# A change to a kernel

A Trainium2 kernel in raw Bass. Each change is traced through the code before it is run; then its result is given, and at the end why.

## The inputs

From the reference program:

~~~python
D_MODEL = 2048
BATCH = 1
SEQ = 256
DEPTH = 2
D_FOURIER = D_MODEL // 2
FOURIER_GROUPS = 8
FOURIER_GROUP_DIM = D_FOURIER // FOURIER_GROUPS
V_HEAD_DIM = 128
D_ATTN = D_MODEL // 2
N_HEADS = D_ATTN // V_HEAD_DIM
QK_NOPE_DIM = 128
QK_ROPE_DIM = 64
QK_HEAD_DIM = QK_NOPE_DIM + QK_ROPE_DIM
Q_LORA_RANK = D_MODEL // 4
KV_LORA_RANK = D_MODEL // 8
D_MIX = D_FOURIER + D_ATTN
IN_SPLITS = (D_FOURIER, D_FOURIER, Q_LORA_RANK, KV_LORA_RANK, QK_ROPE_DIM, D_ATTN)
D_IN = sum(IN_SPLITS)
ROPE_THETA = 10000.0
Q_BLOCK = 128
NORM_EPS = 1e-6
DEEPNORM_ALPHA = (2 * DEPTH) ** 0.25
DEEPNORM_BETA = (8 * DEPTH) ** -0.25
DEPTH_2 = 1
N_META = 16
POOL_WIDTH = D_MODEL // 2
POOL_WINDOWS = (2, 4, 8, 16)
N_POOL_GROUPS = len(POOL_WINDOWS)
POOL_GROUP_DIM = POOL_WIDTH // N_POOL_GROUPS
CONV_WIDTH = D_MODEL // 2
CONV_KERNEL = 31
D_FF = 4 * D_MODEL
IN_COLS = POOL_WIDTH + 2 * CONV_WIDTH + 2 * D_MODEL
RMS_EPS = 1e-6
LN_EPS = 1e-5
_drawn_inputs = setup_inputs
def setup_inputs(seed=0):
    out = dict(first_inputs(seed))
    for name, value in second_inputs(seed + 1).items():
        if name != "x":
            out[name + "_2"] = value
    return out
def setup_inputs(seed=0):
    import zlib
    import numpy as np
    out = dict(_drawn_inputs(seed))
    spreads = {}
    factors = {'b_ada': 6.314,
     'q_norm': 8.0,
     'w_q_b': 3.469,
     'kv_norm': 8.0,
     'b_dw_2': 3.34,
     'conv_ln_b_2': 6.497}
    for name, (base, spread) in spreads.items():
        noise = np.random.default_rng([zlib.crc32(name.encode()), seed]).standard_normal(out[name].shape)
        drawn = base * np.exp(spread * noise) if base else spread * noise
        out[name] = __import__('jax').numpy.asarray(drawn.astype(out[name].dtype))
    for name, factor in factors.items():
        out[name] = (out[name] * factor).astype(out[name].dtype)
    return out
~~~

## The kernel

This version passes the check below. Parts that the changes do not touch are left out, as marked.

~~~python
from contextlib import ExitStack, contextmanager
import numpy as np
import concourse.bass as bass
from concourse import mybir
F32 = mybir.dt.float32
F32R = mybir.dt.float32r
I32 = mybir.dt.int32
ALU = mybir.AluOpType
ACT = mybir.ActivationFunctionType
AX = mybir.AxisListType
P = 128
T = 256
META = 16
TM = T + META
D = 2048
KT = D // P
# ... lines 17 to 20 left out
QT = 512 // P
CT = 256 // P
LAT = QT + CT + 1
CONV = 1024 // P
TAPS = 31
WINDOWS = (2, 4, 8, 16)
FF_BLOCKS = 8192 // D
ALPHA = (2 * DEPTH) ** 0.25
SM_SCALE = 1.0 / float(np.sqrt(192.0))
CH = 16 * P
# ... lines 31 to 46 left out
CHUNKS = B2_FF + 2 * KT * FF_BLOCKS
ADA = 3 * DEPTH * KT
ADA0 = 2 * KT
VECTORS = (("c", KT), ("b_ada", 2 * DEPTH * KT), ("q_norm", DEPTH * QT), ("kv_norm", DEPTH * CT),
           ("g_pre_mix", KT), ("pool_scale", CONV),
           ("b_dw", CONV), ("conv_ln_g", CONV), ("conv_ln_b", CONV),
           ("g_pre_mlp", KT))
COL = {}
NV = 0
for _name, _n in VECTORS:
    COL[_name] = NV
    NV += _n
NC_ = 2 * P + 3
BLK = 512
CW_BANKS = (2, 3, 0, 1)
ROW_BANK = {2: 7, 3: 6, 4: 7}
LAT_ORDER = (4, 5, 0, 1, 2, 3)
PE_ADDS = tuple(L_FOUR + i for i in (6, 8, 9, 10, 11, 12, 13, 14, 15)) \
    + tuple(L_HEAD + i for i in (1, 3, 4, 5, 7, 8, 10, 11, 12, 14, 15)) \
    + tuple(L_OUT + i for i in (3, 6, 9, 11))
PE_BEFORE = {i: i - 2 for i in range(2, 21)} | {i: i - 1 for i in range(21, 24)}
W_ADDS = (0, 2, 4, 5, 7, 8, 10)
R_LNG, R_LNB, R_MIX, R_MLP = 0, DEPTH, 2 * DEPTH, 2 * DEPTH + 1
def slot_of(g):
    o = g % PER_LAYER
    return g % 2 if g >= B2_MIX else (o - (o > L_DFT)) % 2
AHEAD = 3
def gate_chunk(i, b):
    return B2_GATE + (2 * i if isinstance(i, int) and i < AHEAD else 4 * i) + b
def branch_chunk(i, b):
    return B2_GATE + (2 * AHEAD + 2 * i if isinstance(i, int) and i < AHEAD else 4 * i + 2) + b
def early_chunk(q, b):
# ... lines 79 to 81 left out
class Chain:
    def __init__(self, eng, sem):
        self.eng, self.sem, self.n, self.i, self.per = eng, sem, 0, None, 0
    def link(self, ins, lag=0):
        self.n += 1
        ins.then_inc(self.sem, 1)
        n = self.n - lag
        self.eng.wait_ge(self.sem, n if self.i is None else self.i * self.per + n)
# ... lines 90 to 97 left out
def build(nc, stream, ada0, ada, vectors, rows, taps, consts, positions, x, meta, out):
    with ExitStack() as ctx:
        def sb(name, cols, dt=F32):
            return ctx.enter_context(nc.sbuf_tensor(name, [P, cols], dt))
        def sem(name):
            return ctx.enter_context(nc.semaphore(name))
# ... lines 104 to 107 left out
        X = sb("X", 2 * D)
        grow = sb("grow", D)
        a_hi = sb("a_hi", KT * TM, F32R)
        a_lo = sb("a_lo", KT * TM, F32R)
# ... lines 112 to 133 left out
        scratch = nc.dram_tensor("row_scratch", (4, D), F32, kind="Internal").ap()
        row_parts = row[0:P:32, :]
        turned_row = zs[0:KT, 0:P]
        ps = ctx.enter_context(nc.psum_tensor("ps", [P, 8 * 512], F32))
        def bank(b, a=0, n=T):
# ... lines 139 to 143 left out
        def xt(t, j, n=BLK):
            return X[:, t * D + j * BLK:t * D + j * BLK + n]
# ... lines 146 to 154 left out
        def turned_tile(n, k):
            return bank(turn_banks(n, k // 4)[k % 4 // 2], k % 2 * T)
# ... lines 157 to 189 left out
        def v(name, i, n=1):
            return vec[:, bass.ds(COL[name] + i, n)]
# ... lines 192 to 196 left out
        lng, lnb = area[:, 0:D], area[:, D:2 * D]
# ... lines 198 to 211 left out
        def a_tile(t, k, lo=META, n=T):
            return t[:, bass.ds(k * TM + lo, n)]
# ... lines 214 to 220 left out
        col_ps, col_in = sem("col_ps"), sem("col_in")
        ada_landed = [sem("ada_landed0"), sem("ada_landed1")]
        ada_rowed = [sem("ada_rowed0"), sem("ada_rowed1")]
        ada_step, ada_pe, ada_rows = sem("ada_step"), sem("ada_pe"), sem("ada_rows")
        ada_summed = sem("ada_summed")
        mod_ready = sem("mod_ready")
        vec_in = sem("vec_in")
        x_in = sem("x_in")
        small, con_in = sem("small"), sem("con_in")
        ones_set, c_tanh, c_ready = sem("ones_set"), sem("c_tanh"), sem("c_ready")
        quarter_set = sem("quarter_set")
        rope_arg, rope_sin = sem("rope_arg"), sem("rope_sin")
        dve = sem("dve")
# ... lines 234 to 239 stand in the diff
        x_cent, x_sum, x_mean, b_sum = sem("x_cent"), sem("x_sum"), sem("x_mean"), sem("b_sum")
        x_new, x_sq = sem("x_new"), sem("x_sq")
        lat_sq, lat_acc, lat_stat = sem("lat_sq"), sem("lat_acc"), sem("lat_stat")
        lat_y, lat_h, lat_l = sem("lat_y"), sem("lat_h"), sem("lat_l")
        cw_ps, cw_h, cw_l = sem("cw_ps"), sem("cw_h"), sem("cw_l")
        kr_rot, kr_sum, kr_h, kr_l = sem("kr_rot"), sem("kr_sum"), sem("kr_h"), sem("kr_l")
        u_h, u_l = sem("u_h"), sem("u_l")
        t_ps, t_h, t_l, yf_ps = sem("t_ps"), sem("t_h"), sem("t_l"), sem("yf_ps")
        z_tanh, z_ready = sem("z_tanh"), sem("z_ready")
        xn_h, xn_l, uk_h, uk_l = sem("xn_h"), sem("xn_l"), sem("uk_h"), sem("uk_l")
        y_mul, y_h, y_l = sem("y_mul"), sem("y_h"), sem("y_l")
        q_h, q_l, qr_rot = sem("q_h"), sem("q_l"), sem("qr_rot")
        v_h, v_l = sem("v_h"), sem("v_l")
# ... lines 253 to 255 left out
        m_sq, m_acc = sem("m_sq"), sem("m_acc")
        am_y, am_h, am_l = sem("am_y"), sem("am_h"), sem("am_l")
        cv_tanh, cv_in, cv_done = sem("cv_tanh"), sem("cv_in"), sem("cv_done")
        pl_in, pl_sum, pl_h, pl_l = sem("pl_in"), sem("pl_sum"), sem("pl_h"), sem("pl_l")
        gp_h, gp_l = sem("gp_h"), sem("gp_l")
        cm_sum = sem("cm_sum")
        cm_pre, cm_fold, cn_r = sem("cm_pre"), sem("cm_fold"), sem("cn_r")
        cm_ps, cm_cent, cm_sq, cm_acc = sem("cm_ps"), sem("cm_cent"), sem("cm_sq"), sem("cm_acc")
        cn_y, cn_tanh, cn_mul, cn_h, cn_l = (sem(n) for n in ("cn_y", "cn_tanh", "cn_mul", "cn_h", "cn_l"))
        gt_tanh, gt_done = sem("gt_tanh"), sem("gt_done")
        mm_h, mm_l = sem("mm_h"), sem("mm_l")
        wo_out, wo_sq, h_new, h_sq = (sem(n) for n in ("wo_out", "wo_sq", "h_new", "h_sq"))
        f_relu, f_sq, f_hi, f_lo, f_acc = (sem(n) for n in ("f_relu", "f_sq", "f_hi", "f_lo", "f_acc"))
        f_osq, f_mul = sem("f_osq"), sem("f_mul")
# ... lines 270 to 276 stand in the diff
        @block.sync
        def _(sp):
            sp.dma_start(vec[:, :], vectors).then_inc(vec_in, 16)
            sp.dma_start(con[:, :], consts).then_inc(con_in, 16)
            sp.dma_start(pos, positions).then_inc(small, 16)
            sp.dma_start(mt, meta).then_inc(small, 16)
            sp.dma_start(X[:, :].rearrange("p (t d) -> p t d", t=2), x.rearrange("(t p) d -> p t d", p=P))\
                .then_inc(x_in, 16)
            for c in range(3):
                sp.dma_start(ada0_slot(c), ada0[c]).then_inc(ada0_landed[c], 16)
            def load(g, par, waits):
                if waits and isinstance(g, int):
                    if g >= RAW:
                        sp.wait_ge(lo_ready, 2 * g - 2 * RAW + 2)
                    sp.wait_ge(landed[par], 8 * (g - par))
                elif waits:
# ... lines 293 to 325 left out
            for q in range(4):
                sp.wait_ge(y_out, 2 * q + 2)
                t, h = q // 2, q % 2
                sp.dma_start(out[t * P:(t + 1) * P, h * D // 2:(h + 1) * D // 2], xt(t, 2 * h, D // 2)).then_inc(stored, 16)
            sp.wait_ge(stored, 4 * 16)
        @block.gpsimd
        def _(pool):
# ... lines 333 to 362 left out
            for par, r in enumerate((R_LNG, R_LNB)):
# ... lines 364 to 376 left out
            for par, r in enumerate((R_LNG + 1, R_LNB + 1)):
# ... lines 378 to 390 left out
        def _(pe):
# ... lines 392 to 398 left out
            def a_ops(k):
                return a_tile(a_hi, k), a_tile(a_lo, k)
            def am_ops(k):
                return a_tile(a_hi, k, 0, TM), a_tile(a_lo, k, 0, TM)
# ... lines 403 to 417 left out
            def turn_token(n, q, t):
                for i in range(4):
                    if n < 3:
                        src = staged_buf(q)[:, t * BLK + i * P:t * BLK + (i + 1) * P]
                    else:
                        src = X[:, t * D + (4 * q + i) * P:t * D + (4 * q + i + 1) * P]
                    o = pe.transpose(turned_bank(n, q, i, t), src, ident)
                return o
            def turn_tokens(n, q):
                if n == 0 and q >= 2:
                    pe.wait_ge(xn_l, q - 1)
                if n == 1 and q >= 2:
                    pe.wait_ge(fm_y, KT + (4, 12)[q - 2])
                if n >= 2 and q >= 2:
                    pe.wait_ge(ln_lo, 8 * n + 2 * (q - 1))
                for t in range(2):
                    if n == 3:
                        pe.wait_ge(h_new, 4 * t + q + 1)
                    elif n == 0 or q >= 2:
# ... lines 437 to 439 left out
                    o = turn_token(n, q, t)
                o.then_inc(tr_ps, 1)
            def turn_first(n):
                for t in range(2):
                    for q in range(2):
                        if n == 3:
                            pe.wait_ge(h_new, 4 * t + q + 1)
                        else:
                            pe.wait_ge(staged, 8 * n + 2 * t + q + 1)
                        o = turn_token(n, q, t)
                        if t:
                            o.then_inc(tr_ps, 1)
            def piece(l, q, b, kk):
# ... lines 453 to 458 stand in the diff
                    o = mm3(early_ps(b, m), (w_hi[:, at:at + P], w_lo[:, at:at + P]), a_ops(k),
                            k == 0 and m % 2 == 0, k == KT - 1, True)
                if kk == 3:
                    o.then_inc(weights_used, 1)
            def pieces(l, q, b, kks=range(4)):
                for kk in kks:
                    piece(l, q, b, kk)
            def fourier_weights(l, js):
                g = l * PER_LAYER + L_FMIX
                for j in js:
                    if j < 2:
                        half(g, j)
                    elif j == 2:
# ... lines 472 to 475 left out
                            True, True)
                    o.then_inc(weights_used if j == 3 else cw_ps, 1)
            def last_quarter(l):
                pieces(l, 3, 0)
                pieces(l, 3, 1)
                if l:
                    pe.wait_ge(fm_y, 2 * KT)
                else:
                    pe.wait_ge(col_in, 4)
                half(l * PER_LAYER + L_FMIX, 1)
                fourier_weights(l, range(4))
                pieces(l, 3, 2)
            def two_chunks(g, outs, ops, n, q, cs=range(2)):
                for c in cs:
# ... lines 490 to 496 stand in the diff
                        o.then_inc(weights_used, 1)
            def first_two(g, outs, ops, n):
                turn_first(n)
                two_chunks(g, outs, ops, n, 0)
                turn_tokens(n, 2)
                two_chunks(g, outs, ops, n, 1)
                turn_tokens(n, 3)
                two_chunks(g, outs, ops, n, 2, (0,))
                two_chunks(g, outs, ops, n, 3, (0,))
                two_chunks(g, outs, ops, n, 2, (1,))
                two_chunks(g, outs, ops, n, 3, (1,))
            def token_chunk(g, par, q, banks, ops, second_free=None):
                def products(t, kks):
# ... lines 510 to 523 left out
            def last_chunk(g, par, q, t, banks, ops, of_y):
                spares = (y_hi, y_lo) if of_y else (a_hi, a_lo)
# ... lines 526 to 535 left out
                elif q == 3:
# ... lines 537 to 540 left out
            def a_tok(k, t):
                at = k * TM + META + t * P
                return a_hi[:, at:at + P], a_lo[:, at:at + P]
# ... lines 544 to 611 left out
            for l in range(DEPTH):
                G = l * PER_LAYER
                if l:
                    turn_first(1)
                    for q in range(3):
# ... lines 617 to 620 left out
                        if q == 0:
                            pe.wait_ge(fm_y, KT + 8)
# ... lines 623 to 890 left out
            for t, qs in enumerate(((0, 1, 2, 3), (0, 2, 1, 3))):
# ... lines 892 to 897 left out
            def down(f, first, last):
# ... lines 899 to 905 left out
                if last:
                    pe.wait_ge(f_acc, 8 * f + 4)
                    for t, qs in enumerate(((0, 1, 2, 3), (0, 2, 1, 3))):
# ... lines 909 to 927 left out
        def _(ac):
# ... lines 929 to 938 left out
            def last_split(g, q, of_y, used):
# ... lines 940 to 944 left out
                for h in range(2):
                    at = (g + q) % RAW * CH + h * HALF
                    ac.copy(spare(y_hi if of_y else a_hi, q // 2, 4 * h, 4, of_y), tiles(raw[:, at:at + HALF], 4))\
# ... lines 948 to 952 left out
            def root(name, t, eps, n=1, scale=1.0):
                ac.wait_ge(tok_var, TOK[name] + 1)
                if n == 2:
                    of = ln[:, 48:52].rearrange("p (t k) -> p t k", k=2)[:, :, 1]
                    ac.activation(ln[:, 52:54], of, ACT.Sqrt, bias=eps, scale=scale).then_inc(tok_std, 1)
                else:
                    ac.activation(rstd_(t), var(t), ACT.Sqrt, bias=eps, scale=scale).then_inc(tok_std, 1)
            def modulated(n, q):
                if n == 0:
                    if q >= 2:
                        ac.wait_ge(ln_lo, 2 * q - 2)
                else:
                    ac.wait_ge(tr_ps, 4 * n + q + 1)
                for i in range(4):
                    m = 4 * q + i
                    of = turned_tile(n, m) if n else xn(y_hi, q, i, 1).bitcast(F32)
                    ac.activation(staged_buf(q)[:, i * T:(i + 1) * T], of, ACT.Identity,
                                  scale=mod[:, (2 * n + 1) * KT + m:(2 * n + 1) * KT + m + 1],
                                  bias=mod[:, 2 * n * KT + m:2 * n * KT + m + 1]).then_inc(fm_y, 1)
            def scaled(n, q, gain):
                ac.wait_ge(tr_ps, 4 * n + q + 1)
                for m in range(4 * q, 4 * q + 4):
                    ac.activation(a_tile(a_hi, m), turned_tile(n, m), ACT.Copy, scale=v(gain, m)).then_inc(fm_hi, 1)
            ac.wait_ge(vec_in, 16)
            ac.activation(csil[:, 0:KT], v("c", 0, KT), ACT.Tanh, scale=0.5).then_inc(c_tanh, 1)
            def take_row(r):
                ac.wait_ge(ada0_used, 4 * r + 4)
                if r:
                    ac.wait_ge(col_ps, r)
                ac.copy(row[:, :], bank(2, 0, 512)).then_inc(row_in, 1)
            def take_turned(q):
                ac.wait_ge(tr_ps, q + 1)
                ac.copy(xn(y_hi, q), bank(turn_banks(0, q)[0], 0, 4 * T)).then_inc(xn_h, 1)
            ac.wait_ge(rope_arg, 1)
            ac.activation(rope[:, :], zs[:, :], ACT.Sin).then_inc(rope_sin, 1)
            root("pre0", 0, 1e-6, 2)
            take_turned(0)
            take_row(0)
# ... lines 991 to 995 left out
            ac.copy(a_hi[:, :].rearrange("p (k t) -> p k t", k=KT)[:, :, 0:META],
# ... lines 997 to 1009 left out
            for l in range(DEPTH):
# ... lines 1011 to 1040 left out
                def gate_tanh(of):
                    ac.activation(th[:, 0:T], of, ACT.Tanh, scale=0.5).then_inc(z_tanh, 1)
# ... lines 1043 to 1123 left out
                def head(h, first):
# ... lines 1125 to 1140 left out
                    ac.activation(th[:, 0:T], bank(2), ACT.Tanh, scale=0.5).then_inc(z_tanh, 1)
# ... lines 1142 to 1149 left out
                    for qt in range(2):
                        ac.activation(sc[:, qt * T:(qt + 1) * T], bank(5, qt * T), ACT.Exp,
                                      bias=stat[:, 2 + qt:3 + qt], scale=SM_SCALE,
# ... lines 1153 to 1178 left out
                def centred_sums(t):
                    for j in range(4):
                        ac.wait_ge(x_cent, 4 * t + j + 1)
                        if t:
                            ac.wait_ge(x_sq, j + 1)
# ... lines 1184 to 1186 left out
                                      accum_out=sums(t, j, 1)).then_inc(x_sum, 1)
                def squares(t):
                    if l == 0:
                        ac.wait_ge(x_mean, t + 1)
                    for j in range(4):
                        ac.wait_ge(x_new, 8 * l + 4 * t + j + 1)
                        if t and l:
                            ac.wait_ge(x_sq, 8 + j + 1)
                        ac.activation(ada_acc[:, j * BLK:(j + 1) * BLK], xt(t, j), ACT.Square,
                                      bias=0.0 if l else mean(t), accum_out=sums(t, j, 1)).then_inc(x_sq, 1)
                root(f"post{l}", 0, 1e-6)
                split(n, n % 2, slot_of(n), used=n - 3, halves=(0,))
                if l == 0:
# ... lines 1200 to 1210 stand in the diff
            for q in range(4):
                scaled(2, q, "g_pre_mix")
            def mix_tile(j, par, first):
                g, p0 = B2_MIX + MIX * j, B2_MIX + par
                ac.wait_ge(weights_used, g + 1)
                after(g, p0)
                ac.wait_ge(weights_used, g + 2)
                ac.activation(th[:, :], bank(1, 0, TM), ACT.Tanh, scale=0.5).then_inc(cv_tanh, 1)
                after(g + 1, p0 + 1)
                ac.wait_ge(weights_used, g + 3)
                if not first:
                    ac.wait_ge(pl_sum, j)
                ac.copy(pool_z, bank(2, 0, TM)).then_inc(pl_in, 1)
                after(g + 2, p0)
                for b in range(2):
                    ac.wait_ge(weights_used, g + 4 + b)
                    ac.activation(wide[:, bass.ds((2 * j + b) * T, T)], bank(3 + b), ACT.Tanh, scale=0.5)\
# ... lines 1228 to 1239 left out
            def pooled(ms):
                for m in ms:
                    ac.activation(y_hi[:, (CONV + m) * T:(CONV + m + 1) * T], grp_ps(m), ACT.Copy,
                                  scale=v("pool_scale", m)).then_inc(gp_h, 1)
# ... lines 1244 to 1249 left out
            def gate_b(i, b):
# ... lines 1251 to 1254 left out
                ac.activation(gate_buf(i, b), bank(3 + b), ACT.Tanh, scale=0.5).then_inc(gt_tanh, 1)
# ... lines 1256 to 1260 left out
            def gained(p):
                ac.wait_ge(cn_r, p + 1)
                for k in (2 * p, 2 * p + 1):
                    c = conv_out[:, k * T:(k + 1) * T]
                    ac.activation(c, c, ACT.Identity, scale=v("conv_ln_g", k), bias=v("conv_ln_b", k)).then_inc(cn_y, 1)
            def gain_tanh(p):
# ... lines 1267 to 1269 left out
                ac.activation(cn_buf(p), conv_out[:, 2 * p * T:(2 * p + 2) * T], ACT.Tanh, scale=0.5).then_inc(cn_tanh, 1)
            def conv_hi(p):
                ac.wait_ge(cn_mul, p + 1)
                ac.activation(y_hi[:, 2 * p * T:(2 * p + 2) * T], conv_out[:, 2 * p * T:(2 * p + 2) * T],
                              ACT.Copy, scale=0.5).then_inc(cn_h, 1)
# ... lines 1275 to 1310 left out
            for i in range(KT // 2):
# ... lines 1312 to 1316 left out
                to = a_hi[:, i * 2 * TM:(i + 1) * 2 * TM].rearrange("p (k t) -> p k t", k=2)[:, :, META:TM]
                ac.activation(to, wide[:, i * 2 * T:(i + 1) * 2 * T].rearrange("p (k t) -> p k t", k=2),
                              ACT.Copy, scale=0.5).then_inc(mm_h, 1)
# ... lines 1320 to 1340 left out
            root("wo", 0, 1e-6, scale=1.0 / D)
# ... lines 1342 to 1344 left out
            root("wob", 1, 1e-6, scale=1.0 / D)
            for q in range(4):
                scaled(3, q, "g_pre_mlp")
            def up(f, i, b, first):
# ... lines 1349 to 1353 left out
                elif b == 0:
# ... lines 1355 to 1378 left out
            def square_f(j, t):
# ... lines 1380 to 1382 left out
                ac.activation(sc[:, t * BLK:(t + 1) * BLK], wide[:, t * D + j * BLK:t * D + (j + 1) * BLK], ACT.Square,
                              accum_out=sums(t, j, 1)).then_inc(f_osq, 1)
            for b in range(2):
                up(0, 0, b, True)
                ac.activation(wide[:, b * D:(b + 1) * D], X[:, b * D:(b + 1) * D], ACT.Square,
# ... lines 1388 to 1403 left out
            root("out", 0, floor_(0), scale=1.0 / D)
            square_f(3, 1)
            root("outb", 1, floor_(1), scale=1.0 / D)
        @block.vector
        def _(ve):
            own = Chain(ve, dve)
            def split(g, slot, dft=False, halves=range(2)):
                n = HALF // 2 if dft else HALF
                for h in halves:
# ... lines 1413 to 1418 left out
                    ve.tensor_tensor(to, raw[:, bass.ds((g % RAW) * CH + h * n, n)], hi.bitcast(F32),
                                     ALU.subtract).then_inc(lo_ready, 1)
            def after(g, base):
                split(g + 2, slot_of(base + 2))
            def last_split(g, q, of_y):
# ... lines 1424 to 1426 left out
                for h in range(2):
                    ve.wait_ge(hi_ready, 2 * (g + q) + h + 1)
                    at = (g + q) % RAW * CH + h * HALF
                    hi, lo = (spare(s, q // 2, 4 * h, 4, of_y) for s in ((y_hi, y_lo) if of_y else (a_hi, a_lo)))
                    ve.tensor_tensor(lo, tiles(raw[:, at:at + HALF], 4), hi.bitcast(F32), ALU.subtract)\
                        .then_inc(lo_ready, 1)
            def sub_hi(out_, exact, hi):
                return ve.tensor_tensor(out_, exact, hi.bitcast(F32), ALU.subtract)
# ... lines 1435 to 1457 left out
            def rstd(name, part, total_, count, eps):
                ve.tensor_scalar(part, total_, 1.0 / count, eps, ALU.mult, ALU.add).then_inc(ln_var, 1)
                ve.wait_ge(ln_std, NORM[name] + 1)
                own.link(ve.reciprocal(part, part))
            def aggregate(name, t):
                ve.bn_aggr(ln[:, 48 + 2 * t:50 + 2 * t], parts(t)).then_inc(tok_var, 1)
                ve.wait_ge(tok_var, TOK[name] + 1)
            def total(name, t):
                ve.tensor_reduce(var(t), sums(t), AX.X, ALU.add).then_inc(tok_var, 1)
            def invert(name, t, n=1):
                ve.wait_ge(tok_std, TOK[name] + 1)
                own.link(ve.reciprocal(ln[:, 52 + t:52 + t + n], ln[:, 52 + t:52 + t + n]))
            def stage(n, q, ts=range(2)):
                for t in ts:
                    to = staged_buf(q)[:, t * BLK:(t + 1) * BLK]
                    if n < 2:
                        o = ve.tensor_scalar(to, xt(t, q), mean(t), rstd_(t), (ALU.subtract, ALU.add)[n], ALU.mult)
                    else:
                        o = ve.tensor_scalar(to, xt(t, q), rstd_(t), None, ALU.mult)
# ... lines 1477 to 1482 stand in the diff
                        one = pair[:, m % 2 * T:(m % 2 + 1) * T]
                        o = ve.scalar_tensor_tensor(out=one, in0=y_lo[:, m * T:(m + 1) * T].bitcast(F32),
                                                    scalar=mod[:, KT + m:KT + m + 1], in1=one, op0=ALU.mult, op1=ALU.add)
                    own.link(o)
                ve.tensor_copy(two_tiles(a_hi, i), tiles(pair, 2)).then_inc(fm_hi, 1)
# ... lines 1488 to 1497 stand in the diff
            ve.wait_ge(c_tanh, 1)
            own.link(ve.scalar_tensor_tensor(out=csil[:, KT:2 * KT], in0=csil[:, 0:KT], scalar=1.0,
                                             in1=v("c", 0, KT), op0=ALU.add, op1=ALU.mult))
            ve.tensor_scalar(csil[:, KT:2 * KT], csil[:, KT:2 * KT], 0.5, None, ALU.mult).then_inc(c_ready, 1)
            ve.wait_ge(c_ready, 1)
            own.link(ve.memset(quarter, 0.0))
            for k in range(4):
                o = ve.memset(csil[32 * k:32 * k + 1, 8:9], 1.0)
            o.then_inc(quarter_set, 1)
            def add_square(i, acc, squares_sem, acc_sem):
                ve.wait_ge(squares_sem, i + 1)
                sq = sc[:, (i % 2) * 2 * T:(i % 2 + 1) * 2 * T]
                if i:
# ... lines 1511 to 1516 left out
            own.link(ve.tensor_tensor(sc[:, 2 * T:2 * T + KT * META], mt, mt, ALU.mult))
# ... lines 1518 to 1526 left out
            own.link(ve.tensor_copy(ang[:, :], pos))
            own.link(ve.tensor_scalar(ang[:, :], ang[:, :], freq, None, ALU.mult))
            own.link(ve.tensor_scalar(sc[:, T:2 * T], ang[:, :], phase, 1.0 / two_pi, ALU.add, ALU.mult))
            own.link(ve.tensor_scalar(turns_, sc[:, T:2 * T], magic, None, ALU.add))
            own.link(ve.tensor_scalar(turns_, turns_, magic, None, ALU.subtract))
            for c in (c1, c2, c3):
                own.link(ve.scalar_tensor_tensor(out=ang[:, :], in0=turns_, scalar=-c, in1=ang[:, :],
                                                 op0=ALU.mult, op1=ALU.add))
            own.link(ve.tensor_scalar(ang[:, :], ang[:, :], phase, None, ALU.add))
# ... lines 1536 to 1541 left out
            own.link(o)
            own.link(ve.bn_aggr(ln[:, 48:50], parts(0)))
            ve.bn_aggr(ln[:, 50:52], parts(1)).then_inc(tok_var, 1)
            def take_turned(q):
                ve.wait_ge(xn_h, q + 1)
                sub_hi(xn(y_lo, q), bank(turn_banks(0, q)[0], 0, 4 * T), xn(y_hi, q)).then_inc(xn_l, 1)
            ve.wait_ge(tok_var, TOK["pre0"] + 1)
            invert("pre0", 0, 2)
            stage(0, 0)
            stage(0, 1)
            take_turned(0)
            stage(0, 2)
            take_turned(1)
            stage(0, 3)
# ... lines 1556 to 1558 left out
            rstd("meta", meta_rs, bank(1, 0, META), D, 1e-6)
            own.link(ve.tensor_tensor(mt.rearrange("p (k t) -> p k t", k=KT),
                                      mt.rearrange("p (k t) -> p k t", k=KT),
                                      meta_rs.unsqueeze(1).to_broadcast([P, KT, META]), ALU.mult))
            ve.tensor_tensor(mt.rearrange("p (k t) -> p k t", k=KT),
                             mt.rearrange("p (k t) -> p k t", k=KT),
                             v("g_pre_mix", 0, KT).unsqueeze(2).to_broadcast([P, KT, META]), ALU.mult)\
                .then_inc(am_y, 1)
            ve.wait_ge(rope_sin, 1)
            own.link(ve.tensor_scalar(rope[:, :], rope[:, :], sign, None, ALU.mult))
            ve.wait_ge(am_h, 1)
            lo3, hi3 = (t[:, :].rearrange("p (k t) -> p k t", k=KT)[:, :, 0:META] for t in (a_lo, a_hi))
            sub_hi(lo3, mt.rearrange("p (k t) -> p k t", k=KT), hi3).then_inc(am_l, 1)
# ... lines 1572 to 1587 left out
            for l in range(DEPTH):
# ... lines 1589 to 1601 left out
                def cw(j):
# ... lines 1603 to 1606 left out
                    sub_hi(to, bank(b, 0, 512).rearrange("p (g c) -> p g c", g=4), hi).then_inc(cw_l, 1)
# ... lines 1608 to 1611 left out
                def u_part(q, of):
                    ve.wait_ge(u_h, u_count(l, q))
                    sub_hi(u_lo, of, u_hi).then_inc(u_l, 1)
                def t_part(q):
                    ve.wait_ge(t_h, 8 * l + q + 1)
                    sub_hi(t_lo, bank(3, 0, 2 * T), t_hi).then_inc(t_l, 1)
# ... lines 1618 to 1624 left out
                def y_rest(t):
                    ve.wait_ge(y_h, 16 * l + t + 1)
                    sub_hi(y_lo[:, bass.ds(t * T, T)], sc[:, 2 * T:3 * T], y_hi[:, bass.ds(t * T, T)])\
# ... lines 1628 to 1635 left out
                sub_hi(kept_lo, bank(0, 0, 2 * T), kept_hi).then_inc(uk_l, 1)
# ... lines 1637 to 1665 left out
                for (part, whole, count), o in zip(rs_parts, (own.link, lambda ins: ins.then_inc(ln_var, 1))):
                    o(ve.tensor_scalar(part, whole, 1.0 / count, 1e-6, ALU.mult, ALU.add))
                def lat_rstd():
                    ve.wait_ge(ln_std, NORM[f"lat{l}"] + 1)
                    own.link(ve.reciprocal(rs[:, :], rs[:, :]))
# ... lines 1671 to 1685 left out
                def latents(tiles_):
                    if l == 0 and tiles_[0] == 0:
                        lat_rstd()
                    for m in (*tiles_, None):
                        if m is not None:
                            gain = v("q_norm", l * QT + m) if m < QT else v("kv_norm", l * CT + m - QT)
# ... lines 1692 to 1694 left out
                            ve.scalar_tensor_tensor(out=sc[:, (m % 2) * T:(m % 2 + 1) * T], in0=lat_ps(m),
                                                    scalar=gain, in1=row_, op0=ALU.mult, op1=ALU.mult)\
                                .then_inc(lat_y, 1)
                        if m != tiles_[0]:
# ... lines 1699 to 1701 left out
                            sub_hi(lat_lo[:, s], sc[:, (n % 2) * T:(n % 2 + 1) * T], lat_hi[:, s])\
# ... lines 1703 to 1729 left out
                sub_hi(kr_lo, bank(4), kr_hi).then_inc(kr_l, 1)
# ... lines 1731 to 1734 left out
                def turned(h):
                    ve.wait_ge(pt_h, 8 * l + h + 1)
                    sub_hi(pt_lo, bank(3, 0, 2 * T), pt_hi).then_inc(pt_l, 1)
                def head(h, first):
# ... lines 1739 to 1741 left out
                    sub_hi(qn_lo, bank(0), qn_hi).then_inc(q_l, 1)
                    ve.wait_ge(q_h, 3 * (8 * l + h) + 2)
                    sub_hi(kn_lo, bank(1), kn_hi).then_inc(q_l, 1)
                    ve.wait_ge(q_h, 3 * (8 * l + h) + 3)
                    sub_hi(qr_lo, sc[:, 3 * T:4 * T], qr_hi).then_inc(q_l, 1)
# ... lines 1747 to 1763 left out
                    sub_hi(vv_lo, bank(1, T), vv_hi).then_inc(v_l, 1)
# ... lines 1765 to 1768 left out
                    own.link(ve.tensor_reduce(stat[:, 0:2], bank(5, 0, 2 * T).rearrange("p (q k) -> p q k", q=2),
# ... lines 1770 to 1778 left out
                def z_block(j, t):
# ... lines 1780 to 1790 left out
                    own.link(ve.scalar_tensor_tensor(out=xt(t, j), in0=xt(t, j), scalar=ALPHA, in1=tmp,
                                                     op0=ALU.mult, op1=ALU.add))
                    own.link(ve.bn_stats(parts(t)[:, 6 * j:6 * j + 6], xt(t, j)))
                def centred(t):
                    for j in range(4):
                        o = ve.scalar_tensor_tensor(out=xt(t, j), in0=xt(t, j), scalar=mean(t),
                                                    in1=lng[:, j * BLK:(j + 1) * BLK], op0=ALU.subtract, op1=ALU.mult)
                        o.then_inc(x_cent, 1)
                def next_mean(t):
                    ve.wait_ge(x_sum, 4 * t + 4)
                    own.link(ve.tensor_reduce(mean(t), sums(t), AX.X, ALU.add))
                    own.link(ve.tensor_scalar(mean(t), mean(t), rstd_(t), floor_(1), ALU.mult, ALU.add))
                    ve.tensor_scalar(mean(t), mean(t), -1.0 / D, None, ALU.mult).then_inc(x_mean, 1)
# ... lines 1804 to 1836 left out
                    if c and c % 4 == 0:
                        z_block(c // 4 - 1, 1)
                last_split(g + 12, 1, False)
                last_split(g + 12, 2, False)
                z_block(2, 0)
                last_split(g + 12, 3, False)
                z_block(2, 1)
                n, nxt = g + KT, l + 1
                names = (("pre1", "pre1b"), ("mix", "mixb"))[l]
                z_block(3, 0)
                aggregate(f"post{l}", 0)
                ve.wait_ge(aff_in, 32 * (l + 1))
                centred(0)
# ... lines 1850 to 1870 stand in the diff
                for q in range(2):
                    stage(nxt, q, (1,))
                if l == 0:
                    for q in range(4):
                        split_modulated(1, 2 * q)
                        split_modulated(1, 2 * q + 1)
                        if q == 0:
                            split(n + 1, slot_of(n + 1))
                        if q < 2:
                            ve.wait_ge(ln_lo, 8 + 2 * q + 2)
                            stage(1, q + 2)
                        for o in ((), (2, 3), (4, 5, 6), (7, 8, 9))[q]:
                            split(PER_LAYER + o, slot_of(PER_LAYER + o))
                else:
                    for q in range(4):
                        split_scaled(2, 2 * q, "g_pre_mix")
                        split_scaled(2, 2 * q + 1, "g_pre_mix")
                        if q == 0:
                            split(n + 1, slot_of(n + 1))
                        if q < 2:
                            stage(2, q + 2)
            ahead = TAPS - 1 - META
            own.link(ve.memset(pad[:, 0:ahead], 0.0))
            ve.wait_ge(taps_in, 16)
            def taps(j, lo, hi):
                for k in range(lo, hi):
                    w = taps_w[:, j * TAPS + k:j * TAPS + k + 1]
                    acc = mu if k % 2 else conv_out[:, j * T:(j + 1) * T]
                    if k < 2:
                        o = ve.tensor_scalar(acc, pad[:, k:k + T], w, None, ALU.mult)
                    else:
                        o = ve.scalar_tensor_tensor(out=acc, in0=pad[:, k:k + T], scalar=w, in1=acc,
                                                    op0=ALU.mult, op1=ALU.add)
                    own.link(o, lag=1 if k < TAPS - 1 else 0)
            def pool_tile(j):
# ... lines 1906 to 1910 left out
                while n < w:
                    to, first = bufs[0], 2 * n - 1
                    own.link(ve.tensor_tensor(to[:, first:TM], src[:, first:TM], src[:, first - n:TM - n], ALU.add))
                    src, n, bufs = to, 2 * n, bufs[::-1]
                ve.scalar_tensor_tensor(out=zs[:, :], in0=src[:, META:TM], scalar=1.0 / w, in1=pool_z[:, META:TM],
                                        op0=ALU.mult, op1=ALU.subtract).then_inc(pl_sum, 1)
            def sum_tiles(j):
                c = conv_out[:, j * T:(j + 1) * T]
                own.link(ve.tensor_tensor(msum, conv_out[:, 0:T] if j == 1 else msum, c, ALU.add))
            for j in range(CONV):
# ... lines 1921 to 1938 left out
                sub_hi(y_lo[:, s], zs[:, :], y_hi[:, s]).then_inc(pl_l, 1)
# ... lines 1940 to 1943 left out
                own.link(ve.tensor_tensor(c, c, mu, ALU.add))
                ve.tensor_scalar(c, c, 0.5, v("b_dw", j), ALU.mult, ALU.add).then_inc(cv_done, 1)
            def pooled():
                ve.wait_ge(gp_h, CONV)
                for m in range(CONV):
                    s = slice((CONV + m) * T, (CONV + m + 1) * T)
                    ve.scalar_tensor_tensor(out=y_lo[:, s], in0=grp_ps(m), scalar=v("pool_scale", m),
                                            in1=y_hi[:, s].bitcast(F32), op0=ALU.mult, op1=ALU.subtract).then_inc(gp_l, 1)
# ... lines 1952 to 1958 left out
            def conv_lo(p):
                s = slice(2 * p * T, (2 * p + 2) * T)
                ve.wait_ge(cn_h, p + 1)
                ve.scalar_tensor_tensor(out=y_lo[:, s], in0=conv_pair(p), scalar=0.5, in1=y_hi[:, s].bitcast(F32),
                                        op0=ALU.mult, op1=ALU.subtract).then_inc(cn_l, 1)
# ... lines 1964 to 1970 left out
            own.link(ve.tensor_scalar(mu, bank(6), 1.0 / (CONV * P), None, ALU.mult))
            for i in range(CONV // 2):
                s = tiles(conv_pair(i), 2)
                ve.tensor_tensor(s, s, over_tokens(mu, 2), ALU.subtract).then_inc(cm_cent, 1)
# ... lines 1975 to 1984 left out
            own.link(ve.reciprocal(rs[:, 0:T], rs[:, 0:T]))
# ... lines 1986 to 2006 left out
            def branches(i, b):
# ... lines 2008 to 2014 left out
                own.link(ve.scalar_tensor_tensor(out=gb, in0=gate_buf(i, b), scalar=1.0,
# ... lines 2016 to 2021 left out
            with own.loop(AHEAD, KT // 2 - 1, 2) as i:
# ... lines 2023 to 2027 left out
            for i in range(KT // 2):
# ... lines 2029 to 2033 left out
                to, hi = (t[:, i * 2 * TM:(i + 1) * 2 * TM].rearrange("p (k t) -> p k t", k=2)[:, :, META:TM]
                          for t in (a_lo, a_hi))
                ve.scalar_tensor_tensor(out=to, in0=tiles(wide[:, i * 2 * T:(i + 1) * 2 * T], 2), scalar=0.5,
                                        in1=hi.bitcast(F32), op0=ALU.mult, op1=ALU.subtract).then_inc(mm_l, 1)
            def wo_block(j, t):
                ve.wait_ge(wo_sq, 2 * j + t + 1)
                ve.tensor_tensor(wide[:, t * D + j * BLK:t * D + (j + 1) * BLK], bank(wo_bank(j, t), 0, BLK),
                                 grow[:, j * BLK:(j + 1) * BLK], ALU.mult).then_inc(wo_out, 1)
            def h_block(t, j):
                ve.scalar_tensor_tensor(out=xt(t, j), in0=wide[:, t * D + j * BLK:t * D + (j + 1) * BLK],
                                        scalar=rstd_(t), in1=xt(t, j), op0=ALU.mult, op1=ALU.add).then_inc(h_new, 1)
# ... lines 2045 to 2052 left out
            wo_block(2, 1)
            last_split(B2_WO + 12, 2, True)
            last_split(B2_WO + 12, 3, True)
            wo_block(3, 0)
            total("wo", 0)
            ve.wait_ge(wo_out, 7)
            invert("wo", 0)
            for j in range(4):
                h_block(0, j)
            split(B2_FF, slot_of(B2_FF))
            split(B2_FF + 1, slot_of(B2_FF + 1))
            ve.wait_ge(wo_sq, 8)
            total("wob", 1)
# ... lines 2066 to 2074 stand in the diff
                g = B2_FF + 32 * f + 2 * i + b
                r, s = sc[:, b * T:(b + 1) * T], sc[:, (2 + b) * T:(3 + b) * T]
                if first:
                    split(g + 2, slot_of(g), halves=(0,))
                ve.wait_ge(f_relu, m + 1)
                ve.tensor_tensor(s, r, r, ALU.mult).then_inc(f_sq, 1)
                ve.wait_ge(f_sq, m + 1)
                ve.wait_ge(f_hi, m + 1)
                at = bass.ds((2 * i + b) * T, T)
                sub_hi(y_lo[:, at], s, y_hi[:, at]).then_inc(f_lo, 1)
                if first:
                    split(g + 2, slot_of(g), halves=(1,))
                else:
                    after(g, B2_FF + b)
            def down_block(f, j, t):
# ... lines 2090 to 2093 left out
                o = wide[:, t * D + j * BLK:t * D + (j + 1) * BLK]
# ... lines 2095 to 2118 left out
            def scale_f(j, t):
                ve.wait_ge(f_osq, 2 * j + t + 1)
                s = slice(t * D + j * BLK, t * D + (j + 1) * BLK)
# ... lines 2122 to 2129 left out
            own.link(ve.tensor_scalar(ln[:, 54:56], both, 1.0 / D, 1e-6, ALU.mult, ALU.add))
            own.link(ve.scalar_tensor_tensor(out=ln[:, 54:56], in0=ln[:, 54:56], scalar=1e-6, in1=ln[:, 54:56],
# ... lines 2132 to 2146 left out
            for t in range(2):
                down_block(f, 3, t)
                ve.wait_ge(f_osq, 7 + t)
                total(("out", "outb")[t], t)
                scale_f(3, t)
                ve.wait_ge(f_mul, 7 + t)
                invert(("out", "outb")[t], t)
                for j in range(4):
                    ve.scalar_tensor_tensor(out=xt(t, j), in0=wide[:, t * D + j * BLK:t * D + (j + 1) * BLK],
# ... lines 2156 to 2174 left out
def weight_stream(i):
# ... lines 2176 to 2181 left out
    for l in range(DEPTH):
# ... lines 2183 to 2197 left out
        head[1, 0::P // 4, 12 * P:] = np.asarray(i["b_ada"])[l, 2 * D:].reshape(4, BLK)
# ... lines 2199 to 2202 left out
    mix = np.concatenate([np.stack([val, gat, z], axis=1), ga.reshape(CONV, 2, P, CH)], axis=1)
    parts.append(mix.reshape(MIX * CONV, P, CH))
# ... lines 2205 to 2214 left out
    down = np.stack([by_block(w) for w in np.asarray(i["w_down_2"][0]).reshape(FF_BLOCKS, D, D)])
    parts.append(np.concatenate([up, down.reshape(FF_BLOCKS, KT, P, CH)], axis=1).reshape(-1, P, CH))
    return np.concatenate(parts, axis=0)
def kernel(**i):
# ... lines 2219 to 2224 left out
    ada = f32("w_ada").reshape(DEPTH, KT, P, 3, D).transpose(0, 3, 1, 2, 4).reshape(ADA, P, D)[ADA0:]
# ... lines 2226 to 2228 left out
    named = {"c": f32("c"), "b_ada": f32("b_ada")[:, :2 * D], "q_norm": f32("q_norm"), "kv_norm": f32("kv_norm"),
             "g_pre_mix": f32("g_pre_mix_2"),
             "pool_scale": f32("pool_scale_2"), "b_dw": f32("b_dw_2"),
             "conv_ln_g": f32("conv_ln_g_2"), "conv_ln_b": f32("conv_ln_b_2"),
             "g_pre_mlp": f32("g_pre_mlp_2")}
# ... lines 2234 to 2251 left out
    out = nc.dram_tensor("out", (T, D), F32, kind="ExternalOutput").ap()
# ... lines 2253 to 2255 left out
    return y.reshape(1, T, D)
~~~

## The check

Each version is built for the chip and then run in the instruction-level simulator with its race detector on. The run must end, and the outputs must be finite and agree with the reference within bounds. A version can fail by a data race, a semaphore race, a deadlock, NaN or inf, wrong values, a read of memory that it has not written, or a refusal by the build. The simulator fills memory that was never written with NaN and refuses most reads of bytes that still belong to an earlier tile.

## Change 1, to the kernel above

~~~diff
--- before.py
+++ after.py
@@ -234,6 +234,7 @@
         ln_var, ln_std = sem("ln_var"), sem("ln_std")
         tok_var, tok_std = sem("tok_var"), sem("tok_std")
         staged, tr_ps, fm_y, fm_hi, ln_lo = (sem(n) for n in ("staged", "tr_ps", "fm_y", "fm_hi", "ln_lo"))
+        lead_lo = sem("lead_lo")
         taps_in = sem("taps_in")
         grow_in, aff_in, aff_done = sem("grow_in"), sem("aff_in"), sem("aff_done")
         first_tok, z_done = sem("first_tok"), sem("z_done")
@@ -270,7 +271,7 @@
         y_out, stored = sem("y_out"), sem("stored")
         SMALL = 2 * 16
         NORM = {n: i for i, n in enumerate(("meta", "lat0", "lat1", "conv"))}
-        TOK = {n: i for i, n in enumerate(("pre0", "post0", "post0b", "pre1", "pre1b", "post1", "post1b", "mix", "mixb",
+        TOK = {n: i for i, n in enumerate(("pre0", "post0", "pre1", "post0b", "pre1b", "post1", "mix", "post1b", "mixb",
                                            "wo", "wob", "out", "outb"))}
         TOK0 = {"out0": 0, "out1": 4, "wo": 8, "down": 12}
         block = ctx.enter_context(nc.Block())
@@ -453,6 +454,9 @@
                 g, k = l * PER_LAYER + early_chunk(q, b), 4 * q + kk
                 if kk % 2 == 0:
                     half(g, kk // 2)
+                if l and k == 0:
+                    pe.wait_ge(lead_lo, 1)
+                elif k % 2 == 0 or l and k == 1:
                     pe.wait_ge(ln_lo, 8 * l + k // 2 + 1)
                 for m in range(4):
                     at = slot_of(g) * CH + kk * BLK + m * P
@@ -490,7 +494,9 @@
                     if q % 2 == 0:
                         half(g + c, q // 2)
                     for k in range(4 * q, 4 * q + 4):
-                        if k % 2 == 0:
+                        if k == 0:
+                            pe.wait_ge(lead_lo, n)
+                        elif k % 2 == 0 or k == 1:
                             pe.wait_ge(ln_lo, 8 * n + k // 2 + 1)
                         o = mm3(outs[c], wb((g + c) % 2, k), ops(k), k == 0, k == KT - 1)
                     if q == 3:
@@ -1200,11 +1206,11 @@
                     centred_sums(0)
                 split(n, n % 2, slot_of(n), used=n - 3, halves=(1,))
                 squares(0)
+                root(("pre1", "mix")[l], 0, 1e-6, scale=1.0 / D)
                 split(n + 1, (n + 1) % 2, slot_of(n + 1), used=n - 2, halves=(0,))
                 root(f"post{l}b", 1, 1e-6)
                 if l == 0:
                     centred_sums(1)
-                root(("pre1", "mix")[l], 0, 1e-6, scale=1.0 / D)
                 squares(1)
                 root(("pre1b", "mixb")[l], 1, 1e-6, scale=1.0 / D)
                 split(n + 1, (n + 1) % 2, slot_of(n + 1), used=n - 2, halves=(1,))
@@ -1477,6 +1483,15 @@
                     o.then_inc(staged, 1)
             def split_modulated(n, i):
                 pair = staged_buf(i // 2)[:, (i % 2) * 2 * T:(i % 2 + 1) * 2 * T]
+                if n and i == 0:
+                    ve.wait_ge(fm_y, KT * n + 1)
+                    own.link(ve.tensor_copy(a_tile(a_hi, 0), pair[:, 0:T]))
+                    sub_hi(a_tile(a_lo, 0), pair[:, 0:T], a_tile(a_hi, 0)).then_inc(lead_lo, 1)
+                    ve.wait_ge(fm_y, KT * n + 2)
+                    ve.tensor_copy(a_tile(a_hi, 1), pair[:, T:2 * T]).then_inc(fm_hi, 1)
+                    ve.wait_ge(fm_hi, 8 * n + 1)
+                    sub_hi(a_tile(a_lo, 1), pair[:, T:2 * T], a_tile(a_hi, 1)).then_inc(ln_lo, 1)
+                    return
                 ve.wait_ge(fm_y, KT * n + 2 * i + 2)
                 if n == 0:
                     for m in (2 * i, 2 * i + 1):
@@ -1488,10 +1503,12 @@
                 ve.wait_ge(fm_hi, 8 * n + i + 1)
                 sub_hi(two_tiles(a_lo, i), tiles(pair, 2), two_tiles(a_hi, i)).then_inc(ln_lo, 1)
             def split_scaled(n, i, gain):
-                ve.wait_ge(fm_hi, 16 + KT * (n - 2) + 2 * i + 2)
                 for m in (2 * i, 2 * i + 1):
+                    ve.wait_ge(fm_hi, 16 + KT * (n - 2) + m + 1)
                     o = ve.scalar_tensor_tensor(out=a_tile(a_lo, m), in0=turned_tile(n, m), scalar=v(gain, m),
                                                 in1=a_tile(a_hi, m).bitcast(F32), op0=ALU.mult, op1=ALU.subtract)
+                    if m == 0:
+                        o.then_inc(lead_lo, 1)
                 o.then_inc(ln_lo, 1)
             ve.memset(ones[:, :], 1.0)
             ve.memset(bank(2, 0, 512), 0.0).then_inc(ones_set, 1)
@@ -1850,21 +1867,21 @@
                 invert(f"post{l}", 0)
                 shifted_all(0)
                 split(n, slot_of(n))
+                ve.wait_ge(x_sq, 8 * l + 4)
+                total(names[0], 0)
+                invert(names[0], 0)
+                for q in range(2):
+                    stage(nxt, q, (0,))
                 z_block(3, 1)
                 aggregate(f"post{l}b", 1)
                 centred(1)
-                ve.wait_ge(x_sq, 8 * l + 4)
-                total(names[0], 0)
                 invert(f"post{l}b", 1)
                 shifted_all(1)
                 if l == 0:
                     ve.wait_ge(x_new, 8)
                     ve.sem_inc(aff_done, 1)
                     read_mod(4, 6, 2)
-                invert(names[0], 0)
                 ve.wait_ge(x_new, 8 * l + 8)
-                for q in range(2):
-                    stage(nxt, q, (0,))
                 ve.wait_ge(x_sq, 8 * l + 8)
                 total(names[1], 1)
                 invert(names[1], 1)
@@ -2066,9 +2083,12 @@
             wo_block(3, 1)
             ve.wait_ge(wo_out, 8)
             invert("wob", 1)
-            for j in range(4):
+            for j in range(3):
                 h_block(1, j)
-            for i in range(KT // 2):
+            for i in range(2):
+                split_scaled(3, i, "g_pre_mlp")
+            h_block(1, 3)
+            for i in range(2, KT // 2):
                 split_scaled(3, i, "g_pre_mlp")
             def up(f, i, b, first=False):
                 m = 16 * f + 2 * i + b
~~~

### Trace

1. The diff, in order.
   - A new semaphore `lead_lo`.
   - `TOK` reordered: pre1 moves before post0b, and mix before post1b.
   - PE `piece`: k=0 of layer 1 waits `lead_lo` 1, and k=1 waits `ln_lo`.
   - PE `two_chunks`: k=0 waits `lead_lo` n, and k=1 waits `ln_lo` 8n+1.
   - ScalarE: `root("pre1"/"mix")` moves directly behind `squares(0)`.
   - VectorE `split_modulated`: for n=1, i=0 tiles 0 and 1 are split singly (staged_buf, a_hi, a_lo).
   - VectorE `split_scaled`: the `fm_hi` wait becomes per tile (turned PSUM banks, a_lo).
   - VectorE post-layer: token tile 0's total, invert and stage move ahead of `z_block(3, 1)`.
   - VectorE: `h_block(1, 3)` moves behind two `split_scaled(3, ...)` calls.

2. Does `lead_lo` count correctly? The increments are `split_modulated(1, 0)` to 1, `split_scaled(2, 0)` at m=0 to 2, and `split_scaled(3, 0)` at m=0 to 3. The waits are 1 in `piece` with l=1, n=2 for mix and n=3 for mlp. All increments come from VectorE in that order. The values match.

3. Does k=1 see its data? `ln_lo` reaches 8n+1 with tile 1's subtraction. For n=1 it is 9, raised by `sub_hi(a_tile(a_lo, 1), ...)`, which runs after `fm_hi` 9, the increment of the copy into a_hi tile 1. The count of eight `fm_hi` per modulated group survives, since i=0 still increments once. Tile 0's a_hi is ordered by `own.link` before its subtraction, so `lead_lo` 1 covers both. The old `piece` wait sat under `kk % 2 == 0`; the new branch still waits at each even k. Closed.

4. Are `fm_y` waits right in the new branch? `modulated(1, 0)` increments per tile, from 16 to 17 after m=0 and 18 after m=1. The code reads `pair[:, 0:T]` after 17 and `pair[:, T:2 * T]` after 18. These are the bytes `staged_buf(q)[:, i * T:(i + 1) * T]` wrote. The operands are SBUF, so no bank is involved.

5. Do the `TOK` indices match both engines? New indices are post0=1, pre1=2, post0b=3, pre1b=4, post1=5, mix=6, post1b=7, mixb=8. VectorE at l=0 issues aggregate post0, total pre1, aggregate post0b, total pre1b. ScalarE roots run post0, pre1, post0b, pre1b. At l=1 the same pattern gives 5, 6, 7, 8. Each wait of index+1 meets its own increment.

6. Can the earlier `total` deadlock? VectorE waits `x_sq` 8l+4 before `z_block(3, 1)`. ScalarE's `squares(0)` needs `x_new` 8l+4 from `shifted_all(0)`, and for l=0 `x_mean` 1; these come from VectorE work for token 0 issued before. ScalarE's preceding `split(n, ..., halves=(1,))` depends on weights, not on VectorE's `z_block(3, 1)`. `root(pre1)` needs only `tok_var` 3. No cycle shows. `stage(nxt, q, (0,))` reads X tile 0 after `x_sq` 4, which follows `x_new` 4. Whether staged_buf(0..1) shares bytes with an operand PE still reads for the last output block depends on the omitted `staged_buf` definition; the point stays open.

7. Can `h_block(1, 3)` behind two splits deadlock? Three `h_block(1, j)` calls bring `h_new` to 7. `turn_first(3)` needs at most 4+1+1=6. `scaled(3, 0)` waits `tr_ps` 13, then gives `fm_hi` 33 to 36, which satisfies both splits (m=0..3 wait 33, 34, 35, 36). `turn_tokens(3, 2)` needs `h_new` 7 and `ln_lo` 26; the two splits bring 26. `turn_tokens(3, 3)` needs `h_new` 8, given by the moved block. No cycle.

8. Does the per-tile `fm_hi` wait in `split_scaled` keep two engines out of one PSUM bank? The tile address is `bank(turn_banks(n, k // 4)[k % 4 // 2], k % 2 * T)`. Tiles 0 and 1 are columns 0..255 and 256..511 of the same bank: 256 fp32 is 1024 bytes, two fill 2 KiB. Tiles 2 and 3 share the next bank, and tiles 14 and 15 the last pair's bank.

9. ScalarE's `scaled` runs four activations back to back on `turned_tile(n, m)`, with `.then_inc(fm_hi, 1)` and no wait between them. Before, VectorE waited for 16 + 16(n-2) + 2i + 2, so both ScalarE reads of that bank were complete. Now, for n=2 and i=0, VectorE waits for 17, the end of ScalarE's tile 0 read. Its `scalar_tensor_tensor(... in0=turned_tile(n, 0) ...)` reads the bank while ScalarE's next activation reads tile 1 from it. Nothing orders the two: VectorE's next wait of 18 stands after its own tile 0 read, and ScalarE waits for nothing from VectorE. The same occurs at i=3 (tile 6 against 7, wait 23) and at i=7 (wait 31), and for n=3 from 33.

10. Is a read beside a read harmful? The Trainium skill's PSUM page states that two different engines on one bank and the same 32-partition quadrant collide, reads against reads included and disjoint columns included. It reports ScalarE-read with VectorE-read raising the error on every execute, with wrong data for the readers. Both instructions cover all 128 partitions, so the quadrants coincide. The columns being disjoint gives no protection. Nearby code holds to this rule: `pooled` on VectorE waits `gp_h` for all CONV tiles before its first `grp_ps` read.

11. Does any other wait hide the overlap? For i=0 VectorE arrives at `split_scaled(2, 0)` right after stage work, while PE must still transpose before ScalarE can begin, so VectorE blocks on 17 and is released exactly as ScalarE moves to tile 1. The overlap is therefore the expected schedule. The split_modulated hunk escapes it because its reads are in SBUF.

12. Weighing: counts, the token reorder and the h_block move close on printed lines; the staging alias is unseen. The per-tile wait leaves a ScalarE read and a VectorE read of one PSUM bank unordered, first in the mix normalisation and again before the mlp. The forecast is a PSUM bank conflict reported as a data race.

Verdict before the run: it fails with a data race (chance of passing: 12 in 100).

### Result

The version failed with a data race.

~~~text
PsumBankConflict: PSUM bank conflict (core 0): DVE READ(ps) and the earlier Activation READ(ps) both use PSUM bank 2, partitions 0-31, and nothing orders them: the earlier instruction is Activation instruction #596 and engine DVE is only synchronized with Activation instructions through #595.
Prior Instruction I-11644 : ACT Activation out=[dt.float32r@a_hi_set+288:[[4352, 128], [1, 256]]] in=[dt.float32@ps_set+1280:[[4096, 128], [1, 256]], 0, dt.float32@vec_set+93:[[156, 128], [1, 1]], 0] func=ActivationFunctionType.Copy  update:S[fm_hi]++1
Current Instruction I-14979 : DVE TensorScalarPtr wait:S[fm_hi]>=17 out=[dt.float32r@a_lo_set+16:[[4352, 128], [1, 256]]] in=[dt.float32@ps_set+1024:[[4096, 128], [1, 256]], dt.float32@vec_set+92:[[156, 128], [1, 1]], dt.float32@a_hi_set+16:[[4352, 128], [1, 256]]] op0=AluOpType.mult reverse0=False op1=AluOpType.subtract reverse1=False apply_transpose=False is_tensor_scalar_addr=False is_scalar_tensor_tensor=True is_tensor_tensor_scan=False negate_second_output=False  update:S[lead_lo]++1
~~~

## Trying a fix

Step 9 found this fault. The DVE read at ps_set+1024, released by fm_hi>=17, is tile 0; Activation #596 reads tile 1 at +1280, both in bank 2. The loop covers every i for n=2 and n=3, so one pair wait before it mends all.

~~~diff
--- before.py
+++ after.py
@@ -1504,6 +1504,6 @@
                 sub_hi(two_tiles(a_lo, i), tiles(pair, 2), two_tiles(a_hi, i)).then_inc(ln_lo, 1)
             def split_scaled(n, i, gain):
+                ve.wait_ge(fm_hi, 16 + KT * (n - 2) + 2 * i + 2)
                 for m in (2 * i, 2 * i + 1):
-                    ve.wait_ge(fm_hi, 16 + KT * (n - 2) + m + 1)
                     o = ve.scalar_tensor_tensor(out=a_tile(a_lo, m), in0=turned_tile(n, m), scalar=v(gain, m),
                                                 in1=a_tile(a_hi, m).bitcast(F32), op0=ALU.mult, op1=ALU.subtract)
~~~

Waiting for 18 at n=2, i=0 puts both ScalarE reads of bank 2 before either VectorE read, and likewise for each later pair. lead_lo still rises after tile 0. The two early mlp splits need fm_hi 34 and 36, both given by scaled(3, 0), which needs only tr_ps 13, so no cycle arises. The remaining risk is a later conflict or wrong values from the moved staging, whose buffer definition is left out. Chance of passing: 87 in 100.

The patched version passed the check.

The run confirms that the pair wait ends the conflict in both normalisations; the patched version was not run on a chip. It cures the fault by giving up the overlap of VectorE's first split of a pair with ScalarE's second read. `lead_lo`, the earlier staging and the moved `h_block(1, 3)` stay. The forecast's "needs only tr_ps 13" leaves out that `scaled(3, 0)` also stands behind `root("wob", 1, 1e-6, scale=1.0 / D)`.

## Why change 1 failed

The rule is on the Trainium skill's PSUM page: two engines may not use one bank and quadrant at once, even when both only read. Before change 1, `split_scaled` waited for both tiles of a pair, so ScalarE had left the bank and its next read fell in another. On a chip, the page reports status 1004 and mostly wrong reader data when such reads overlap.

The trace in hindsight. Steps 8 and 9 decided it, and the message bears both out. The recounted waits 23, 31 and 33, `tr_ps` 13, `h_new` 6, 7 and 8, `ln_lo` 26 and the `TOK` indices agree with the printed lines.

Step 6 left the `staged_buf` alias open, since its definition is left out. The patched version keeps that earlier staging and the checker raises nothing there, but the printed lines alone do not settle it. Step 11's "expected schedule" is a timing guess, though the missing order does not depend on it.

To carry over. When a wait on another engine's PSUM reads is narrowed from a pair of tiles to one tile, compute each tile's bank and 32-partition quadrants: if the partner tile shares the bank and a quadrant, the other engine's next read there must be ordered too, even when both only read disjoint columns.
